# A change to a kernel

A Trainium2 kernel in raw Bass. Each change is traced through the code before it is run; then its result is given, and at the end why.

## The inputs

From the reference program:

~~~python
D_MODEL = 1024
BATCH = 1
SEQ = 256
DEPTH = 2
N_HEADS = 8
QK_NOPE_DIM = 128
QK_ROPE_DIM = 64
QK_DIM = QK_NOPE_DIM + QK_ROPE_DIM
V_HEAD_DIM = 128
Q_LORA_RANK = 384
KV_LORA_RANK = 256
ROPE_THETA = 10000.0
Q_BLOCK = 128
POOL_WINDOWS = (2, 4, 8, 16)
N_POOL_GROUPS = 4
POOL_GROUP_DIM = 128
POOL_DIM = N_POOL_GROUPS * POOL_GROUP_DIM
N_BRANCHES = 2
IN_DIM = POOL_DIM + Q_LORA_RANK + KV_LORA_RANK + QK_ROPE_DIM + N_BRANCHES * D_MODEL
SPLIT_POINTS = (POOL_DIM,
                POOL_DIM + Q_LORA_RANK,
                POOL_DIM + Q_LORA_RANK + KV_LORA_RANK,
                POOL_DIM + Q_LORA_RANK + KV_LORA_RANK + QK_ROPE_DIM)
D_FF = 2816
NORM_EPS = 1e-6
kernel_name = "macaron_gated_pool_mla_trunk"
_drawn_inputs = setup_inputs
def setup_inputs(seed: int = 0) -> dict:
    key = jax.random.key(seed)
    ks = jax.random.split(key, 24)
    f32 = jnp.float32
    def w(k, shape, fan_in):
        return jax.random.normal(k, shape, f32) * (fan_in ** -0.5)
    def gain(k, shape):
        return 1.0 + 0.02 * jax.random.normal(k, shape, f32)
    L, D = DEPTH, D_MODEL
    offsets = jax.random.randint(ks[1], (BATCH, 1), 0, 4096, dtype=jnp.int32)
    positions = offsets + jnp.arange(SEQ, dtype=jnp.int32)[None, :]
    return {
        "x": jax.random.normal(ks[0], (BATCH, SEQ, D), f32),
        "positions": positions,
        "norm_ffn1": gain(ks[2], (L, D)),
        "ffn1_up": w(ks[3], (L, D, 2 * D_FF), D),
        "ffn1_down": w(ks[4], (L, D_FF, D), D_FF),
        "norm_mix": gain(ks[5], (L, D)),
        "w_in": w(ks[6], (L, D, IN_DIM), D),
        "b_gate": 0.02 * jax.random.normal(ks[7], (L, N_BRANCHES * D), f32),
        "pool_maps": w(ks[8], (L, N_POOL_GROUPS, POOL_GROUP_DIM, POOL_GROUP_DIM), POOL_GROUP_DIM),
        "pool_scale": 1.0 + 0.1 * jax.random.normal(ks[9], (L, POOL_DIM), f32),
        "w_pool_proj": w(ks[10], (L, POOL_DIM, D), POOL_DIM),
        "q_latent_norm": gain(ks[11], (L, Q_LORA_RANK)),
        "w_uq": w(ks[12], (L, Q_LORA_RANK, N_HEADS * QK_DIM), Q_LORA_RANK),
        "kv_latent_norm": gain(ks[13], (L, KV_LORA_RANK)),
        "w_ukv": w(ks[14], (L, KV_LORA_RANK, N_HEADS * (QK_NOPE_DIM + V_HEAD_DIM)), KV_LORA_RANK),
        "w_attn_proj": w(ks[15], (L, N_HEADS * V_HEAD_DIM, D), N_HEADS * V_HEAD_DIM),
        "w_out": w(ks[16], (L, D, D), D),
        "norm_ffn2": gain(ks[17], (L, D)),
        "ffn2_up": w(ks[18], (L, D, 2 * D_FF), D),
        "ffn2_down": w(ks[19], (L, D_FF, D), D_FF),
        "final_norm": gain(ks[20], (D,)),
    }
def setup_inputs(seed=0):
    import zlib
    import numpy as np
    out = dict(_drawn_inputs(seed))
    spreads = {}
    factors = {'norm_ffn1': 4.667,
     'norm_mix': 4.07,
     'b_gate': 8.0,
     'q_latent_norm': 8.0,
     'kv_latent_norm': 8.0,
     'norm_ffn2': 5.67,
     'final_norm': 2.956}
    for name, (base, spread) in spreads.items():
        noise = np.random.default_rng([zlib.crc32(name.encode()), seed]).standard_normal(out[name].shape)
        drawn = base * np.exp(spread * noise) if base else spread * noise
        out[name] = __import__('jax').numpy.asarray(drawn.astype(out[name].dtype))
    for name, factor in factors.items():
        out[name] = (out[name] * factor).astype(out[name].dtype)
    return out
~~~

## The kernel

This version passes the check below. Parts that the changes do not touch are left out, as marked.

~~~python
import numpy as np
from contextlib import ExitStack
import concourse.bass as bass
from concourse import mybir
F32 = mybir.dt.float32
F32R = mybir.dt.float32r
I32 = mybir.dt.int32
ACT = mybir.ActivationFunctionType
ALU = mybir.AluOpType
AX = mybir.AxisListType
P = 128
S, D, DEPTH = 256, 1024, 2
TB = S // P
KD = D // P
HEADS, NOPE, ROPE, VD = 8, 128, 64, 128
QK = NOPE + ROPE
QR, KVR = 384, 256
# ... lines 18 to 21 left out
FF = 2816
# ... lines 23 to 27 left out
CH = 256
NCH = FF // CH
KCH = CH // P
GROUP = 2048
WARM, KEEP = 5, 3
RING = 3
N512 = 512
# ... lines 35 to 37 left out
QW = 2 * QK
FFN_GROUPS = 3 * NCH
M_Q, M_KV, M_POOL, M_G0, M_G1, M_G2, M_MAPS, M_G3 = 0, 2, 4, 6, 8, 10, 12, 13
M_PAIR = 15
M_PP = M_PAIR + 2 * PAIRS
M_AP = M_PP + 2
M_WO = M_AP + 4
MIX_GROUPS = M_WO + 4
MIX0 = FFN_GROUPS
# ... lines 47 to 52 stand in the diff
PI_LOW = float(np.nextafter(np.float32(np.pi), np.float32(0)))
ROT_STEPS = 4 + TB + 2 * 8 + 6
QN, QRO, KN, VV = range(4)
PART_ORDER = [(p, part) for p in range(2) for part in (QN, KN, VV, QRO)]
PART_ORDER += [(2, QN), (2, KN), (2, VV), (2, QRO), (3, QN), (3, KN), (3, QRO), (3, VV)]
GU_BANK, TR_BANK = 4, 6
NORM_T_BANK = ((6, 7), (0, 2))
MERGE_T_BANK = ((6, 7), (3, 1))
def shape_constants():
# ... lines 62 to 66 left out
    for g, w in enumerate(WINDOWS):
# ... lines 68 to 72 left out
    half = ROPE // 2
# ... lines 74 to 88 left out
class Event:
    def __init__(self, sem, per_layer, first=0):
        self.sem, self.per_layer, self.first = sem, per_layer, first
    def upto(self, layer, n):
        return layer * self.per_layer + (n + self.first)
def trunk(nc, x_in, positions, gains, ffn1_up, ffn1_down, w_in, b_gate, pool_maps, pool_scale,
          w_pool_proj, q_latent_norm, w_uq, kv_latent_norm, w_ukv, w_attn_proj, w_out,
          ffn2_up, ffn2_down, c_ident, c_causal, c_window, c_inv_count, c_rotary, out):
    with ExitStack() as ctx:
# ... lines 98 to 101 left out
        def event(name, per_layer, first=0):
            return Event(sem(name), per_layer, first)
        x = sb("x", [P, TB, D])
        xs = sb("xs", [P, TB, D])
        raw = sb("raw", [P, RING, GROUP])
        w_hi = sb("w_hi", [P, RING, GROUP], F32R)
        w_lo = sb("w_lo", [P, RING, GROUP], F32R)
        xT = sb("xT", [P, 2, KD, S], F32R)
        pair1 = sb("pair1", [P, 2, KD, S], F32R)
        small_T = sb("small_T", [P, 2, 4 * S], F32R)
        latT = sb("latT", [P, 2, 3 + 3, S], F32R)
        oT = sb("oT", [P, 2, HEADS, S], F32R)
# ... lines 114 to 116 left out
        scores = sb("scores", [P, 2, 3 * S])
# ... lines 118 to 123 left out
        rot = sb("rot", [P, 2 * S])
        pscale = sb("pscale", [P, DEPTH, PG])
        stat = sb("stat", [P, 32])
        psum = ctx.enter_context(nc.psum_tensor("psum", [P, 8, N512], F32))
        silu_sb = scores[:, 0, 0:TB * CH].rearrange("p (t n) -> p t n", t=TB)
# ... lines 129 to 134 stand in the diff
        kvlat_s = xs[:, 1, 0:TB * 3 * P].rearrange("p (t n) -> p t n", t=TB)
        rot_a = xs[:, 1, 3 * S:3 * S + TB * ROPE].rearrange("p (t n) -> p t n", t=TB)
        rot_b = xs[:, 1, 3 * S + TB * ROPE:3 * S + 2 * TB * ROPE].rearrange("p (t n) -> p t n", t=TB)
        qlT, kvT, krT = latT[:, :, 0:3, :], latT[:, :, 3:5, :], latT[:, :, 5, :]
        rot_f = rot[:, 0:S]
        rot_t = rot[:, S:2 * S].rearrange("p (t c n) -> p t c n", t=TB, c=2)
        def pair(p, part):
            if (p, part) == (2, VV):
                return oT[:, :, HEADS - 2:HEADS, :]
            buf = (xT, pair1)[p % 2]
# ... lines 145 to 164 left out
        loads_begun = sem("loads_begun")
        raw_landed = [sem(f"raw_landed{i}") for i in range(RING)]
# ... lines 167 to 178 left out
        w_hi_done = event("w_hi_done", GROUPS)
        w_lo_done = event("w_lo_done", GROUPS, RING)
        w_used = event("w_used", GROUPS, RING)
# ... lines 182 to 191 left out
        norm_lo = event("norm_lo", 3 * QUARTERS, QUARTERS)
        sq_done = event("sq_done", 3 * TB)
        ms_done = event("ms_done", 3 * TB)
        rstd_done = event("rstd_done", 3 * TB)
        gu_done = event("gu_done", 2 * NCH)
# ... lines 197 to 204 stand in the diff
        lat_ms = event("lat_ms", 2)
        lat_rstd, lat_scale = event("lat_rstd", 2), event("lat_scale", 2)
        lat_normed = event("lat_normed", 2)
        krot_step = event("krot_step", 4)
        lat_tr, lat_hi, lat_lo = event("lat_tr", 2 * TB), event("lat_hi", 2 * TB), event("lat_lo", 2 * TB)
# ... lines 210 to 224 left out
        ups, downs = (ffn1_up, ffn2_up), (ffn1_down, ffn2_down)
        def blk(t):
            return slice(t * P, (t + 1) * P)
        def flat(v, i):
            return v[:, i].rearrange("p a n -> p (a n)")
        def products(eng, L, ev, i, t, g):
            if t == 0:
                eng.wait_ge(ev.sem, ev.upto(L, i + 1))
            else:
                eng.wait_ge(w_used.sem, w_used.upto(L, g + 1))
# ... lines 235 to 240 left out
        def half(h):
            return slice(h * N512, (h + 1) * N512)
        def part_count(p, part):
            return PART_ORDER.index((p, part)) + 1
        def y_ready(eng, L, s, h, t):
            n = TB * h + t
            if s != 2:
                g = FFN_GROUPS if s == 1 else GROUPS
                if n == 3:
                    eng.wait_ge(w_used.sem, w_used.upto(L, g))
                else:
                    eng.wait_ge(y_done.sem, y_done.upto(L, (0 if s == 1 else 5) + n + 1))
            elif t == 0:
                eng.wait_ge(y_done.sem, y_done.upto(L, 3 + h + 1))
            else:
                eng.wait_ge(w_used.sem, w_used.upto(L, MIX0 + M_WO + 2 * h + 2))
# ... lines 257 to 263 stand in the diff
            return xs[:, p % 2, half(1)]
        def part_products(eng, L, p, part):
            products(eng, L, part_done, 2 * p + part // 2, part % 2, MIX0 + M_PAIR + 2 * p + part // 2)
        def banks(b):
            return psum[:, b:b + 2, :].rearrange("p b n -> p (b n)")
        def mix_source(m, L):
# ... lines 270 to 277 left out
            for c, m0 in enumerate((M_G0, M_G1, M_G2, M_G3)):
# ... lines 279 to 292 left out
        def split_pieces(m):
# ... lines 294 to 301 left out
            def src(a, b):
# ... lines 303 to 306 left out
            return [(dst(0, NOPE), src(0, NOPE)), (dst(2 * NOPE, ROPE), src(NOPE, QK))]
        block = ctx.enter_context(nc.Block())
        @block.sync
        def _(sp):
            def load(L, q, r, src, dst=None):
                if dst is None:
                    k, n = src.shape[1:]
                    dst = raw[:, r, 0:k * n].rearrange("p (k n) -> p k n", k=k)
                sp.wait_ge(w_lo_done.sem, w_lo_done.upto(L, RING * q + r + 1 - RING))
                sp.sem_inc(loads_begun, 1)
                sp.dma_start(dst, src).then_inc(raw_landed[r], 16)
            def load_up(L, f, q, r, j, a):
                src = ups[f][L, a * 4 * P:(a + 1) * 4 * P, :].rearrange("(k p) (u n) -> p k u n", p=P, u=2)
# ... lines 320 to 325 stand in the diff
                src = ups[0][0, a * 4 * P:(a + 1) * 4 * P, :].rearrange("(k p) (u n) -> p k u n", p=P, u=2)
                dst = raw[:, a, :].rearrange("p (k u n) -> p k u n", k=4, u=2)
                for k in range(4):
                    sp.dma_start(dst[:, k], src[:, k, :, 0:CH]).then_inc(first_landed[a][k], 16)
            def ffn(L, f):
                q0 = f * FFN2_0 // RING
                if L == 0 and f == 0:
                    load_first(0)
                    for t in range(TB):
                        sp.dma_start(x[:, t, half(1)], x_in[0, blk(t), half(1)]).then_inc(x_landed[1][t], 16)
                    load_first(1)
# ... lines 337 to 353 stand in the diff
                ffn(L, 0)
                for m in range(MIX_GROUPS):
                    load(L, (MIX0 + m) // RING, m % RING, mix_source(m, L))
                ffn(L, 1)
            out_v = out.rearrange("b (t p) d -> p (b t) d", p=P)
            for t in range(TB):
                for h in range(2):
                    sp.wait_ge(out_rows[h], t + 1)
                    sp.dma_start(out_v[:, t, half(h)], xs[:, t, half(h)]).then_inc(out_landed, 16)
            sp.wait_ge(out_landed, 16 * TB * 2)
        @block.gpsimd
        def _(pool):
            def broadcast(dst, src, landed):
                return pool.dma_start(dst, src.to_broadcast(list(dst.shape))).then_inc(landed, 16)
# ... lines 368 to 370 left out
            def load_tables():
                pool.wait_ge(act_done.sem, act_done.upto(0, 4 * TB))
# ... lines 373 to 381 left out
            def rsqrt(dst, src, width, done):
                return pool.tensor_tensor(dst, src, half_neg[:, 0:width], ALU.pow).then_inc(done.sem, 1)
# ... lines 384 to 399 left out
            def rotary_angles():
# ... lines 401 to 404 left out
                for t in range(TB):
                    cols = slice(S + t * P, S + (t + 1) * P)
# ... lines 407 to 441 left out
            def rest(L):
# ... lines 443 to 482 left out
        def _(act):
            def split(L, q, r, m=None, twos=0):
                per_layer = GROUPS // RING + 2 * UPS[r]
                act.wait_ge(raw_landed[r], (L * per_layer + q + 1 + twos - (2 if r < 2 else 0)) * 16)
                act.wait_ge(w_used.sem, w_used.upto(L, RING * q + r + 1 - RING))
                for dst, src in split_pieces(m):
                    last = act.activation(dst(w_hi[:, r, :]), src(raw[:, r, :]), ACT.Copy)
                last.then_inc(w_hi_done.sem, 1)
# ... lines 491 to 495 left out
            def first_norm(h, t):
# ... lines 497 to 500 left out
                act.activation(xT[:, 0, 4 * h:4 * h + 4, blk(t)], first_x(h, t), ACT.Copy).then_inc(norm_hi.sem, 1)
# ... lines 502 to 508 left out
            def begin():
                act.sem_inc(w_hi_done.sem, 1)
                act.wait_ge(gain_turned, 1)
                act.activation(gain_T, psum[:, 1, 0:KD], ACT.Copy).then_inc(gain_kept, 1)
# ... lines 513 to 531 left out
            def high(L, after, n, dst, src, done):
                act.wait_ge(after.sem, after.upto(L, n))
                act.activation(dst, src, ACT.Copy).then_inc(done.sem, 1)
# ... lines 535 to 541 left out
            def norm_one(L, s, h, t):
                high(L, norm_tr, quarter(s, h, t), xT[:, 0, 4 * h:4 * h + 4, blk(t)],
                     tr_view(NORM_T_BANK[h][t]), norm_hi)
            def norm(L, s, h):
                for t in range(TB):
                    norm_one(L, s, h, t)
            def rstd(t):
                return stat[:, NRS + t:NRS + t + 1]
            def silu(L, f, j):
# ... lines 551 to 577 stand in the diff
                    split(L + 1, 0, 0, None, 1)
                hidden(L, f, j)
            def operands(L, p, which):
                for part in which:
                    src = psum[:, 2 + part, :]
                    if part == QRO:
                        high(L, rope_done, p + 1, flat(pair(p, part), 0), rope_rows(p), part_hi)
# ... lines 585 to 588 left out
                    act.activation(flat(pair(p, part), 0), src, ACT.Copy).then_inc(part_hi.sem, 1)
# ... lines 590 to 596 left out
            def softmax(L, p):
# ... lines 598 to 600 left out
                for i, (cols, bank) in enumerate(zip(ROWS, (6, 6, 7, 7))):
                    n = cols.stop - cols.start
                    src = psum[:, bank, (i % 2) * n:(i % 2 + 1) * n]
# ... lines 604 to 615 left out
            def latent_squares(L, i):
                done, m, bank, dst, n = ((q_done, M_Q, 4, qlat_s, QR), (kv_done, M_KV, 2, kvlat_s, KVR))[i]
# ... lines 618 to 750 left out
        def _(dve):
            def mul_add(dst, a, c, b):
                return dve.scalar_tensor_tensor(out=dst, in0=a, scalar=c, in1=b, op0=ALU.mult, op1=ALU.add)
            def times(dst, a, b):
                return dve.tensor_tensor(dst, a, b, ALU.mult)
            def minus(dst, a, b):
                return dve.tensor_tensor(dst, a, b, ALU.subtract)
            def split(L, q, r, m=None):
                dve.wait_ge(w_hi_done.sem, w_hi_done.upto(L, RING * q + r + 1))
                for dst, src in split_pieces(m):
                    last = minus(dst(w_lo[:, r, :]), src(raw[:, r, :]), dst(w_hi[:, r, :].bitcast(F32)))
                last.then_inc(w_lo_done.sem, 1)
# ... lines 763 to 767 left out
            def low(L, high_done, n, dst, src, hi, done):
                dve.wait_ge(high_done.sem, high_done.upto(L, n))
                minus(dst, src, hi.bitcast(F32)).then_inc(done.sem, 1)
# ... lines 771 to 787 left out
            def rstd(t):
                return stat[:, NRS + t:NRS + t + 1]
# ... lines 790 to 866 left out
            def last_rows():
                dve.wait_ge(gain_landed, DEPTH * 3 * 16)
                for t in range(TB):
                    for h in range(2):
# ... lines 871 to 873 left out
                        else:
                            dve.wait_ge(w_used.sem, w_used.upto(DEPTH - 1, GROUPS))
                        mul_add(x[:, t, half(h)], psum[:, 2 * t + h, :], 0.5, x[:, t, half(h)]).then_inc(final_x, 1)
# ... lines 877 to 881 left out
                times(xs[:, 1, half(1)], x[:, 1, half(1)], gain[:, half(1)]).then_inc(final_last, 1)
# ... lines 883 to 885 left out
                dve.tensor_scalar(xs[:, 1, half(1)], xs[:, 1, half(1)], rstd(1), None, ALU.mult).then_inc(out_rows[1], 1)
            def final_mean(t):
                part, ms = stat[:, LMS + t:LMS + t + 1], stat[:, NMS + t:NMS + t + 1]
                dve.wait_ge(final_sq, 2 * t + 2)
                dve.tensor_scalar(part, stat[:, LSQ + 2 * t:LSQ + 2 * t + 1], 1.0 / D, EPS,
                                  ALU.mult, ALU.add).then_inc(final_part, 1)
                dve.wait_ge(final_part, t + 1)
                mul_add(ms, stat[:, LSQ + 2 * t + 1:LSQ + 2 * t + 2], 1.0 / D, part).then_inc(final_ms, 1)
            def final_scale(t, h):
                dve.wait_ge(final_rstd, t + 1)
                dve.scalar_tensor_tensor(out=xs[:, t, half(h)], in0=x[:, t, half(h)], scalar=rstd(t),
                                         in1=gain[:, half(h)], op0=ALU.mult, op1=ALU.mult).then_inc(out_rows[h], 1)
            def into_ffn2(L):
# ... lines 899 to 906 left out
                update(L, 2, 1, 1)
                norm_low(L, 2, 1, 0)
                split(L, FFN2_0 // RING, 2)
                norm_low(L, 2, 1, 1)
# ... lines 911 to 943 stand in the diff
                    dve.wait_ge(bias_landed, (L + 1) * 16 * TB)
                    products(dve, L, gate_done, c, t, MIX0 + (M_G0, M_G1, M_G2, M_G3)[c] + 1)
                    mul_add(g, psum[:, t, :], rstd(t), g).then_inc(gate_biased.sem, 1)
            def latent_norm(L, i):
                bank, dst, n, g0 = ((4, qlat_s, QR, 0), (2, kvlat_s, KVR, QR))[i]
                dve.wait_ge(lat_scale.sem, lat_scale.upto(L, i + 1))
                dve.wait_ge(latg_landed, (L + 1) * 32)
                for t in range(TB):
                    c = LRS + 2 * i + t
                    last = dve.scalar_tensor_tensor(out=dst[:, t, 0:n], in0=psum[:, bank + t, 0:n],
                                                    scalar=stat[:, c:c + 1], in1=lat_gain[:, g0:g0 + n],
                                                    op0=ALU.mult, op1=ALU.mult)
                last.then_inc(lat_normed.sem, 1)
            def latent_mean_squares(L, i):
                n = (QR, KVR)[i]
                dve.wait_ge(lat_sq.sem, lat_sq.upto(L, 2 * i + 2))
                dve.tensor_scalar(stat[:, LMS + 2 * i:LMS + 2 * i + 2], stat[:, LSQ + 2 * i:LSQ + 2 * i + 2],
                                  1.0 / n, EPS, ALU.mult, ALU.add).then_inc(lat_ms.sem, 1)
            def rotate_key(L):
# ... lines 963 to 973 left out
                dve.tensor_tensor(k, rot_a, rot_b, ALU.add).then_inc(krot_step.sem, 1)
# ... lines 975 to 984 left out
            def pool_scale_rows(L, i):
                products(dve, L, pool_done, 0, i, MIX0 + M_MAPS)
                src = banks(6)
# ... lines 988 to 992 left out
                else:
                    scale = pscale[:, bass.ds(L, 1), :].rearrange("p l g -> p (l g)")
# ... lines 995 to 1001 left out
            def operands(L, p, which):
                for part in which:
                    src = psum[:, 2 + part, :]
                    if part == QRO:
                        src = rope_rows(p)
                    low(L, part_hi, part_count(p, part), flat(pair(p, part), 1), src, flat(pair(p, part), 0), part_lo)
            def scale(L, p):
# ... lines 1009 to 1015 left out
            def maxima(L, p):
# ... lines 1017 to 1020 left out
                for i, (bank, n) in enumerate(((6, S), (6, S), (7, P), (7, P))):
                    src = psum[:, bank, (i % 2) * n:(i % 2 + 1) * n]
# ... lines 1023 to 1037 left out
            def gate_b(L, n):
                for t in range(TB):
                    cols = slice(n * N512, (n + 1) * N512)
# ... lines 1041 to 1147 left out
        def _(pe):
            def passes(dst, a_hi, a_lo, b_hi, b_lo, first, last):
                nc.tensor.matmul(dst, a_hi, b_hi, start=first, stop=False)
                nc.tensor.matmul(dst, a_hi, b_lo, start=False, stop=False)
                return nc.tensor.matmul(dst, a_lo, b_hi, start=False, stop=last)
            def wait(ev, L, n):
                pe.wait_ge(ev.sem, ev.upto(L, n))
            def weights(L, q, r):
                wait(w_lo_done, L, RING * q + r + 1)
                return w_hi[:, r, :], w_lo[:, r, :]
# ... lines 1158 to 1165 left out
            def turn_norm(L, s, h, t):
                if h:
                    wait(normed_late[t], L, s)
                else:
                    wait(normed, L, normed_count(s, t))
                tiles(psum[:, NORM_T_BANK[h][t], :], xs[:, t, half(h)], 4, norm_tr)
            def turn_merged(L, h, t):
                wait(merged, L, TB * h + t + 1)
                tiles(psum[:, MERGE_T_BANK[h][t], :], xs[:, t, half(h)], 4, mrg_tr)
            def project(w, width, bank, a, stat_T, halves, done=None, before=None, piece=None):
                hi, lo = w
                for t in range(TB):
                    if before is not None:
                        before(t)
                    for k in range(4):
                        if piece is not None and t == 0:
                            piece(k)
                        cols = slice(k * width, (k + 1) * width)
                        last = passes(psum[:, bank[t], 0:width], stat_T[:, 0, 4 * a + k, blk(t)],
                                      stat_T[:, 1, 4 * a + k, blk(t)], hi[:, cols], lo[:, cols],
                                      first=(a == 0 and k == 0), last=(a == halves - 1 and k == 3))
                    if t == 0 and done is not None:
                        last.then_inc(done.sem, 1)
                last.then_inc(w_used.sem, 1)
            def first_product(L, s, w0, w1, width, bank, done, piece=(None, None)):
                def first_half(t):
                    if t == 1:
                        turn_norm(L, s, 1, 0)
                    wait(norm_lo, L, quarter(s, 0, t))
# ... lines 1195 to 1198 left out
                project(w, width, bank, 1, xT, 2, done, before=lambda t: wait(norm_lo, L, quarter(s, 1, t)), piece=piece[1])
            def turn_first(h, t):
                pe.wait_ge(x_landed[h][t], 16)
                tiles(psum[:, NORM_T_BANK[h][t], :], x[:, t, half(h)], 4, norm_tr)
            def whole_products(bank):
                for t in range(TB):
                    if t == 1:
                        turn_first(1, 0)
                    wait(normed, 0, t + 1 - TB)
                    for k in range(4):
                        if t == 0:
                            pe.wait_ge(first_landed[0][k], 16)
                        if k == 2:
                            turn_first(t, 1)
                        last = nc.tensor.matmul(psum[:, bank[t], :], first_x(0, t)[:, k, :],
                                                raw[:, 0, k * N512:(k + 1) * N512], start=(k == 0), stop=False)
# ... lines 1215 to 1231 stand in the diff
                        between(i)
                    for k in range(KCH):
# ... lines 1234 to 1244 stand in the diff
                if f == 0 and L == 0:
                    whole_products(gu)
                    def next_piece(k):
                        if k < 3:
                            pe.wait_ge(first_lo, k + 1)
                        else:
                            wait(w_lo_done, 0, 2)
                    project((w_hi[:, 1, :], w_lo[:, 1, :]), N512, gu, 1, xT, 2, gu_done,
                            before=lambda t: wait(norm_lo, 0, quarter(0, 1, t)), piece=next_piece)
                elif f == 0:
# ... lines 1255 to 1277 stand in the diff
                    down(L, f, q0 + NCH - 1, 2, NCH - 1, turn_next)
                    turn_norm(L, 2 * f + 1, 0, 1)
            def free(L, p, part):
                if p and part == QRO:
                    wait(rope_in, L, p)
                elif p:
                    wait(part_lo, L, part_count(p - 1, part))
            def pair_queries(L, p):
                hi, lo = mix_weights(L, M_PAIR + 2 * p)
                for part, tile0, count in ((QN, 0, 2), (QRO, 2, 1)):
                    free(L, p, part)
                    for i in range(count):
                        for k in range(3):
                            cols = slice(k * QW + (tile0 + i) * P, k * QW + (tile0 + i + 1) * P)
                            last = passes(psum[:, 2 + part, i * S:(i + 1) * S], hi[:, cols], lo[:, cols],
# ... lines 1293 to 1295 left out
                last.then_inc(w_used.sem, 1)
            def pair_keys(L, p):
                hi, lo = mix_weights(L, M_PAIR + 2 * p + 1)
                free(L, p, KN)
                for i in range(2):
                    for k in range(2):
                        cols = slice(k * N512 + i * 2 * P, k * N512 + i * 2 * P + P)
# ... lines 1303 to 1313 left out
                last.then_inc(w_used.sem, 1)
            def pair_scores(L, p):
                wait(part_lo, L, part_count(p, QRO))
                if p:
                    wait(exp_done, L, p)
                else:
                    wait(pool_scaled, L, 2)
                q, qr, k = pair(p, QN), pair(p, QRO), pair(p, KN)
                for t, bank, n in ((1, 6, S), (0, 7, P)):
                    for i in range(2):
                        dst = psum[:, bank, i * n:(i + 1) * n]
                        passes(dst, q[:, 0, i, blk(t)], q[:, 1, i, blk(t)], k[:, 0, i, 0:n], k[:, 1, i, 0:n],
                               first=True, last=False)
                        last = passes(dst, qr[:, 0, i, blk(t)], qr[:, 1, i, blk(t)], krT[:, 0, 0:n], krT[:, 1, 0:n],
                                      first=False, last=True)
# ... lines 1329 to 1352 left out
            def latent(L, i):
                bank, src = ((4, qlat_s), (2, kvlat_s))[i]
# ... lines 1355 to 1370 left out
            def pool_mix(L):
                hi, lo = mix_weights(L, M_MAPS)
# ... lines 1373 to 1486 left out
~~~

## The check

Each version is built for the chip and then run in the instruction-level simulator with its race detector on. The run must end, and the outputs must be finite and agree with the reference within bounds. A version can fail by a data race, a semaphore race, a deadlock, NaN or inf, wrong values, a read of memory that it has not written, or a refusal by the build. The simulator fills memory that was never written with NaN and refuses most reads of bytes that still belong to an earlier tile.

## Change 1, to the kernel above

~~~diff
--- before.py
+++ after.py
@@ -47,6 +47,15 @@
 FFN2_0 = FFN_GROUPS + MIX_GROUPS
 GROUPS = 2 * FFN_GROUPS + MIX_GROUPS
 UPS = (NCH, 1, NCH - 1)
+SEVEN = NCH - 2
+A11, A21, A12, A22, S1, S3, S2, S4 = range(8)
+B11, B12, B21, B22 = range(4)
+T1, T3, T2, T4 = range(4)
+PLAIN, SUMS = 0, 1
+FIRST = ((A11, PLAIN, B11, 4), (A12, PLAIN, B21, 0))
+SECOND = ((S4, PLAIN, B22, 1), (S1, SUMS, T1, 5), (S3, SUMS, T3, 7))
+THIRD = ((S2, SUMS, T2, 6), (A22, SUMS, T4, 2))
+WORK_BANK = 3
 assert GROUPS % RING == 0 and FFN2_0 % RING == 0 and FFN_GROUPS % RING == 0
 ROUND = 1.5 * 2.0 ** 23
 TWO_PI = (6.28125, float(np.float32(0.0019350051879882812)), 3.0199159819344e-07)
@@ -129,6 +138,10 @@
         act_sb = scores[:, 1, 0:TB * CH].rearrange("p (t n) -> p t n", t=TB)
         tmp = scores[:, :, :].rearrange("p a n -> p (a n)")[:, 0:PG * S]
         poolT = oT[:, :, 0:PG, :]
+        tsum = xs[:, :, :].rearrange("p a n -> p (a n)")
+        tsum_hi, tsum_lo = (oT[:, i, :, :].rearrange("p a n -> p (a n)") for i in range(2))
+        m1, u2, u3 = (tsum[:, i * N512:(i + 1) * N512] for i in range(3))
+        hidT, hid_sums = scores[:, :, 2 * S:3 * S], rot[:, :].rearrange("p (a n) -> p a n", a=2)
         mixT = xp[:, :, :].rearrange("p s (g t) -> p s g t", g=PG)
         xpt = xp[:, :, :].rearrange("p s (t n) -> p s t n", t=TB)
         qlat_s = xs[:, 0, 0:TB * QR].rearrange("p (t n) -> p t n", t=TB)
@@ -197,8 +210,16 @@
         silu_done = event("silu_done", 2 * NCH * TB)
         act_done = event("act_done", 2 * NCH * TB)
         hid_tr = event("hid_tr", 2 * NCH)
-        hid_hi = event("hid_hi", 2 * NCH)
-        hid_lo = event("hid_lo", 2 * NCH)
+        hid_hi = event("hid_hi", 2)
+        hid_lo = event("hid_lo", 2)
+        hid_copied = event("hid_copied", 2 * (SEVEN + 1))
+        plainA_hi, plainA_lo = event("plainA_hi", 2 * (SEVEN + 1)), event("plainA_lo", 2 * (SEVEN + 1))
+        sumA_step = event("sumA_step", 2 * 3 * SEVEN)
+        sumA_hi, sumA_lo = event("sumA_hi", 2 * SEVEN), event("sumA_lo", 2 * SEVEN)
+        plainB_hi, plainB_lo = event("plainB_hi", 2 * SEVEN), event("plainB_lo", 2 * SEVEN)
+        sumB_step = event("sumB_step", 2 * 3 * SEVEN)
+        sumB_hi, sumB_lo = event("sumB_hi", 2 * 2 * SEVEN), event("sumB_lo", 2 * 2 * SEVEN)
+        m1_copied, joined = event("m1_copied", 2), event("joined", 2 * 8)
         y_done = event("y_done", 3 + 2 + 3)
         q_done, kv_done, xp_done = event("q_done", 1), event("kv_done", 1), event("xp_done", 1)
         lat_sq = event("lat_sq", 2 * TB)
@@ -257,7 +278,19 @@
         def tr_view(bank):
             return psum[:, bank, :].rearrange("p (k n) -> p k n", k=4)
         def hid_cols(j):
-            return slice(KCH * S, 2 * KCH * S) if isinstance(j, int) and j == NCH - 1 else slice(0, KCH * S)
+            return slice(KCH * S, 2 * KCH * S) if j == NCH - 1 else slice(0, KCH * S)
+        def gu_bank(j, t):
+            if not isinstance(j, int) or 2 <= j < NCH - 1:
+                return WORK_BANK
+            return {0: (4, 5), 1: (WORK_BANK, 7), NCH - 1: (WORK_BANK, 4)}[j][t]
+        def tr_bank(j):
+            return TR_BANK if isinstance(j, int) and j in (0, NCH - 1) else WORK_BANK
+        def quad(v, i):
+            return v[:, i * N512:(i + 1) * N512]
+        def hid_tile(v, i):
+            return v[:, i % 4 // 2, i % 2 * P:(i % 2 + 1) * P]
+        def two(v):
+            return v.rearrange("p (a n) -> p a n", a=2)
         def gu_group(f, j):
             return f * FFN2_0 + (1 if isinstance(j, int) and j == 0 else 3 * j)
         def rope_rows(p):
@@ -320,6 +353,11 @@
                 dst = raw[:, r, :].rearrange("p (k u n) -> p k u n", k=4, u=2)
                 load(L, q, r, src[:, :, 0, bass.ds(j * CH, CH)], dst[:, :, 0, :])
                 sp.dma_start(dst[:, :, 1, :], src[:, :, 1, bass.ds(j * CH, CH)]).then_inc(raw_landed[r], 16)
+            def load_seven(L, f, q, j):
+                sp.wait_ge(sumB_step.sem, sumB_step.upto(L, (f * SEVEN + j - 1) * 3 + 3))
+                sp.sem_inc(loads_begun, 1)
+                sp.dma_start(raw[:, 1, :].rearrange("p (k n) -> p k n", k=KCH),
+                             downs[f][L, bass.ds(j * CH, CH), :].rearrange("(k p) n -> p k n", p=P)).then_inc(raw_landed[1], 16)
             def load_down(L, f, q, r, j):
                 load(L, q, r, downs[f][L, bass.ds(j * CH, CH), :].rearrange("(k p) n -> p k n", p=P))
             def load_first(a):
@@ -337,17 +375,15 @@
                 else:
                     load_up(L, f, q0, 0, 0, 0)
                     load_up(L, f, q0, 1, 0, 1)
-                begun = 1
+                load_up(L, f, q0, 2, 1, 0)
                 if L == 0 and f == 0:
-                    begun = 2
-                    load_up(L, f, q0, 2, 1, 0)
                     sp.wait_ge(whole_done, 1)
-                    load_up(L, f, q0 + 1, 0, 1, 1)
-                    load_down(L, f, q0 + 1, 1, 0)
-                with nc.sync.Fori(begun, NCH) as j:
+                load_up(L, f, q0 + 1, 0, 1, 1)
+                load_down(L, f, q0 + 1, 1, 0)
+                with nc.sync.Fori(2, NCH) as j:
                     load_up(L, f, q0 + j - 1, 2, j, 0)
                     load_up(L, f, q0 + j, 0, j, 1)
-                    load_down(L, f, q0 + j, 1, j - 1)
+                    load_seven(L, f, q0 + j, j - 1)
                 load_down(L, f, q0 + NCH - 1, 2, NCH - 1)
             sp.dma_start(first_gain, gains[0:1, :].rearrange("o (k n) -> (o k) n", k=KD)).then_inc(gain_row_landed, 16)
             for L in range(DEPTH):
@@ -551,27 +587,67 @@
                 if isinstance(j, int) and j == 0:
                     act.wait_ge(rstd_done.sem, rstd_done.upto(L, 2 * TB * f + TB))
                 for t in range(TB):
-                    products(act, L, gu_done, f * NCH + j, t, gu_group(f, j))
-                    act.activation(silu_sb[:, t, :], psum[:, GU_BANK + t, 0:CH], ACT.Silu,
-                                   scale=rstd(t)).then_inc(silu_done.sem, 1)
+                    silu_rows(L, f, j, t)
+            def silu_rows(L, f, j, t):
+                products(act, L, gu_done, f * NCH + j, t, gu_group(f, j))
+                act.activation(silu_sb[:, t, :], psum[:, gu_bank(j, t), 0:CH], ACT.Silu,
+                               scale=rstd(t)).then_inc(silu_done.sem, 1)
             def hidden(L, f, j):
                 high(L, hid_tr, f * NCH + j + 1, small_T[:, 0, hid_cols(j)], psum[:, TR_BANK, :], hid_hi)
+            def copy_hidden(L, f, j):
+                if not (isinstance(j, int) and j == 0):
+                    act.wait_ge(plainA_lo.sem, plainA_lo.upto(L, f * (SEVEN + 1) + j))
+                high(L, hid_tr, f * NCH + j + 1, hidT, two(psum[:, tr_bank(j), :]), hid_copied)
+            def plainA(L, f, d):
+                if not (isinstance(d, int) and d == 0):
+                    act.wait_ge(w_used.sem, w_used.upto(L, RING * (f * FFN2_0 // RING + d) + 2))
+                high(L, hid_copied, f * (SEVEN + 1) + d + 1, two(small_T[:, 0, 0:N512]), hidT, plainA_hi)
+            def sumA(L, f, d):
+                high(L, sumA_step, (f * SEVEN + d) * 3 + 3, two(small_T[:, 0, N512:2 * N512]), hid_sums, sumA_hi)
+            def plainB(L, f, d):
+                q = f * FFN2_0 // RING + d + 1
+                act.wait_ge(raw_landed[1], (L * (GROUPS // RING + 2 * UPS[1]) + q - 1 + (f + 1) * UPS[1]) * 16)
+                act.wait_ge(w_used.sem, w_used.upto(L, RING * q + 2 - RING))
+                act.activation(quad(w_hi[:, 1, :], B11), quad(raw[:, 1, :], B11), ACT.Copy)
+                act.activation(w_hi[:, 1, B21 * N512:], raw[:, 1, B21 * N512:], ACT.Copy).then_inc(plainB_hi.sem, 1)
+            def sumB(L, f, d):
+                for i, steps in enumerate((1, 3)):
+                    cols = slice(2 * i * N512, 2 * (i + 1) * N512)
+                    act.wait_ge(sumB_step.sem, sumB_step.upto(L, (f * SEVEN + d) * 3 + steps))
+                    last = act.activation(tsum_hi[:, cols], tsum[:, cols], ACT.Copy)
+                    last.then_inc(sumB_hi.sem, 1)
+                act.sem_inc(w_hi_done.sem, 1)
             def ffn(L, f):
                 q0 = f * FFN2_0 // RING
                 u0, u2 = f * UPS[0], f * UPS[2]
                 silu(L, f, 0)
                 split(L, q0 + 1, 0, None, u0 + 2)
-                with nc.scalar.Fori(1, NCH - 1) as j:
-                    split(L, q0 + j, 1, None, (f + 1) * UPS[1])
-                    hidden(L, f, j - 1)
+                plainB(L, f, 0)
+                copy_hidden(L, f, 0)
+                plainA(L, f, 0)
+                sumB(L, f, 0)
+                sumA(L, f, 0)
+                split(L, q0 + 1, 2, None, u2 + 2)
+                silu(L, f, 1)
+                split(L, q0 + 2, 0, None, u0 + 3)
+                copy_hidden(L, f, 1)
+                with nc.scalar.Fori(2, NCH - 1) as j:
+                    plainA(L, f, j - 1)
+                    plainB(L, f, j - 1)
+                    sumA(L, f, j - 1)
+                    silu_rows(L, f, j, 0)
+                    sumB(L, f, j - 1)
                     split(L, q0 + j, 2, None, u2 + j + 1)
-                    silu(L, f, j)
+                    silu_rows(L, f, j, 1)
                     split(L, q0 + j + 1, 0, None, u0 + j + 2)
+                    copy_hidden(L, f, j)
                 j = NCH - 1
+                plainA(L, f, SEVEN)
+                high(L, plainA_hi, f * (SEVEN + 1) + SEVEN + 1, m1, psum[:, 4, :], m1_copied)
                 split(L, q0 + j, 1, None, (f + 1) * UPS[1])
-                hidden(L, f, j - 1)
+                silu_rows(L, f, j, 0)
                 split(L, q0 + j, 2, None, u2 + UPS[2])
-                silu(L, f, j)
+                silu_rows(L, f, j, 1)
                 if f == 0:
                     split_mix(L, 0)
                 elif L < DEPTH - 1:
@@ -911,33 +987,118 @@
                 mean_squares(L, 2)
             def hidden_product(L, f, j):
                 for t in range(TB):
-                    n = (f * NCH + j) * TB + t + 1
-                    dve.wait_ge(silu_done.sem, silu_done.upto(L, n))
-                    dve.scalar_tensor_tensor(out=act_sb[:, t, :], in0=psum[:, GU_BANK + t, CH:2 * CH], scalar=rstd(t),
-                                             in1=silu_sb[:, t, :], op0=ALU.mult, op1=ALU.mult).then_inc(act_done.sem, 1)
+                    hidden_rows(L, f, j, t)
+            def hidden_rows(L, f, j, t):
+                n = (f * NCH + j) * TB + t + 1
+                dve.wait_ge(silu_done.sem, silu_done.upto(L, n))
+                dve.scalar_tensor_tensor(out=act_sb[:, t, :], in0=psum[:, gu_bank(j, t), CH:2 * CH], scalar=rstd(t),
+                                         in1=silu_sb[:, t, :], op0=ALU.mult, op1=ALU.mult).then_inc(act_done.sem, 1)
             def hidden(L, f, j):
-                low(L, hid_hi, f * NCH + j + 1, small_T[:, 1, hid_cols(j)], psum[:, TR_BANK, :],
+                low(L, hid_hi, f + 1, small_T[:, 1, hid_cols(j)], psum[:, TR_BANK, :],
                     small_T[:, 0, hid_cols(j)], hid_lo)
+            def half_split(L, q, r, i):
+                if i == 0:
+                    dve.wait_ge(w_hi_done.sem, w_hi_done.upto(L, RING * q + r + 1))
+                cols = slice(i * GROUP // 2, (i + 1) * GROUP // 2)
+                last = minus(w_lo[:, r, cols], raw[:, r, cols], w_hi[:, r, cols].bitcast(F32))
+                if i:
+                    last.then_inc(w_lo_done.sem, 1)
+            def plainA(L, f, d):
+                low(L, plainA_hi, f * (SEVEN + 1) + d + 1, two(small_T[:, 1, 0:N512]), hidT,
+                    two(small_T[:, 0, 0:N512]), plainA_lo)
+            def addA(L, f, d):
+                n = (f * SEVEN + d) * 3
+                tile = lambda i: hid_tile(hidT if i < 4 else hid_sums, i)
+                dve.wait_ge(hid_copied.sem, hid_copied.upto(L, f * (SEVEN + 1) + d + 1))
+                if not (isinstance(d, int) and d == 0):
+                    dve.wait_ge(sumA_lo.sem, sumA_lo.upto(L, f * SEVEN + d))
+                dve.tensor_tensor(tile(S1), tile(A21), tile(A22), ALU.add)
+                minus(tile(S3), tile(A11), tile(A21)).then_inc(sumA_step.sem, 1)
+                dve.wait_ge(sumA_step.sem, sumA_step.upto(L, n + 1))
+                minus(tile(S2), tile(S1), tile(A11)).then_inc(sumA_step.sem, 1)
+                dve.wait_ge(sumA_step.sem, sumA_step.upto(L, n + 2))
+                minus(tile(S4), tile(A12), tile(S2)).then_inc(sumA_step.sem, 1)
+            def sumA(L, f, d):
+                low(L, sumA_hi, f * SEVEN + d + 1, two(small_T[:, 1, N512:2 * N512]), hid_sums,
+                    two(small_T[:, 0, N512:2 * N512]), sumA_lo)
+            def plainB(L, f, d):
+                dve.wait_ge(plainB_hi.sem, plainB_hi.upto(L, f * SEVEN + d + 1))
+                minus(quad(w_lo[:, 1, :], B11), quad(raw[:, 1, :], B11), quad(w_hi[:, 1, :], B11).bitcast(F32))
+                rest = slice(B21 * N512, GROUP)
+                minus(w_lo[:, 1, rest], raw[:, 1, rest], w_hi[:, 1, rest].bitcast(F32)).then_inc(plainB_lo.sem, 1)
+            def addB(L, f, d):
+                n = (f * SEVEN + d) * 3
+                b = raw[:, 1, :].rearrange("p (k c n) -> p k c n", k=2, c=2)
+                dve.wait_ge(plainB_hi.sem, plainB_hi.upto(L, f * SEVEN + d + 1))
+                if not (isinstance(d, int) and d == 0):
+                    dve.wait_ge(sumB_lo.sem, sumB_lo.upto(L, (f * SEVEN + d) * 2))
+                minus(tsum[:, 0:2 * N512].rearrange("p (c n) -> p c n", c=2), b[:, :, 1, :],
+                      b[:, 0, :, :]).then_inc(sumB_step.sem, 1)
+                dve.wait_ge(sumB_step.sem, sumB_step.upto(L, n + 1))
+                minus(quad(tsum, T2), b[:, 1, 1, :], quad(tsum, T1)).then_inc(sumB_step.sem, 1)
+                dve.wait_ge(sumB_step.sem, sumB_step.upto(L, n + 2))
+                minus(quad(tsum, T4), b[:, 1, 0, :], quad(tsum, T2)).then_inc(sumB_step.sem, 1)
+            def sumB(L, f, d):
+                for i in range(2):
+                    cols = slice(2 * i * N512, 2 * (i + 1) * N512)
+                    dve.wait_ge(sumB_hi.sem, sumB_hi.upto(L, (f * SEVEN + d) * 2 + i + 1))
+                    minus(tsum_lo[:, cols], tsum[:, cols], tsum_hi[:, cols].bitcast(F32)).then_inc(sumB_lo.sem, 1)
+                dve.wait_ge(sumB_lo.sem, sumB_lo.upto(L, (f * SEVEN + d) * 2 + 2))
+                dve.sem_inc(w_lo_done.sem, 1)
+            def into_x(L, f, n, t, h, src, after):
+                dve.wait_ge(joined.sem, joined.upto(L, 8 * f + after))
+                mul_add(x[:, t, half(h)], src, 0.5, x[:, t, half(h)]).then_inc(joined.sem, 1)
+            def join_first(L, f):
+                dve.wait_ge(w_used.sem, w_used.upto(L, RING * (f * FFN2_0 // RING + SEVEN) + 2))
+                dve.wait_ge(m1_copied.sem, m1_copied.upto(L, f + 1))
+                into_x(L, f, 1, 0, 0, m1, 0)
+                dve.tensor_tensor(u2, psum[:, 6, :], m1, ALU.add).then_inc(joined.sem, 1)
+                dve.wait_ge(joined.sem, joined.upto(L, 8 * f + 2))
+                dve.tensor_tensor(u3, psum[:, 7, :], u2, ALU.add).then_inc(joined.sem, 1)
+                into_x(L, f, 4, 0, 1, u2, 2)
+            def join_second(L, f):
+                into_x(L, f, 5, 1, 0, u3, 3)
+                into_x(L, f, 6, 0, 1, psum[:, 5, :], 4)
+                into_x(L, f, 7, 1, 1, u3, 3)
+                into_x(L, f, 8, 1, 1, psum[:, 5, :], 7)
             def ffn(L, f):
                 q0 = f * FFN2_0 // RING
                 hidden_product(L, f, 0)
                 split(L, q0 + 1, 0)
-                with nc.vector.Fori(1, NCH - 1) as j:
-                    split(L, q0 + j, 1)
-                    hidden(L, f, j - 1)
-                    split(L, q0 + j, 2)
-                    hidden_product(L, f, j)
+                plainB(L, f, 0)
+                addB(L, f, 0)
+                addA(L, f, 0)
+                plainA(L, f, 0)
+                sumB(L, f, 0)
+                sumA(L, f, 0)
+                hidden_product(L, f, 1)
+                split(L, q0 + 1, 2)
+                split(L, q0 + 2, 0)
+                with nc.vector.Fori(2, NCH - 1) as j:
+                    addA(L, f, j - 1)
+                    plainA(L, f, j - 1)
+                    plainB(L, f, j - 1)
+                    sumA(L, f, j - 1)
+                    hidden_rows(L, f, j, 0)
+                    addB(L, f, j - 1)
+                    sumB(L, f, j - 1)
+                    half_split(L, q0 + j, 2, 0)
+                    hidden_rows(L, f, j, 1)
+                    half_split(L, q0 + j, 2, 1)
                     split(L, q0 + j + 1, 0)
                 j = NCH - 1
+                plainA(L, f, SEVEN)
+                join_first(L, f)
+                hidden_rows(L, f, j, 0)
                 split(L, q0 + j, 1)
-                hidden(L, f, j - 1)
+                join_second(L, f)
+                hidden_rows(L, f, j, 1)
                 split(L, q0 + j, 2)
-                hidden_product(L, f, j)
+                hidden(L, f, j)
                 if f == 0:
                     split_mix(L, 0)
                 elif L < DEPTH - 1:
                     split(L + 1, 0, 0)
-                hidden(L, f, j)
             def gate(L, c):
                 for t in range(TB):
                     g = gates[:, t, c * N512:(c + 1) * N512]
@@ -1215,17 +1376,21 @@
                 last.then_inc(whole_done, 1)
                 nc.tensor.sem_inc(w_used.sem, 1)
             def turn_hidden(L, f, j):
-                for t in range(TB):
-                    wait(act_done, L, (f * NCH + j) * TB + t + 1)
+                wait(act_done, L, (f * NCH + j) * TB + TB)
+                for t in range(TB):
                     for k in range(KCH):
-                        last = nc.tensor.transpose(psum[:, TR_BANK, k * S + t * P:k * S + (t + 1) * P],
+                        last = nc.tensor.transpose(psum[:, tr_bank(j), k * S + t * P:k * S + (t + 1) * P],
                                                    act_sb[:, t, k * P:(k + 1) * P], ident[:, :])
                 last.then_inc(hid_tr.sem, 1)
             def down(L, f, q, r, j, between=None):
                 hi, lo = weights(L, q, r)
                 at = hid_cols(j).start
-                wait(hid_lo, L, f * NCH + j + 1)
-                first, final = isinstance(j, int) and j == 0, isinstance(j, int) and j == NCH - 1
+                final = j == NCH - 1
+                if final:
+                    wait(hid_lo, L, f + 1)
+                else:
+                    wait(plainA_lo, L, (f + 1) * (SEVEN + 1))
+                    wait(act_done, L, (f * NCH + NCH - 1) * TB + 1)
                 order = [(t, n) for n in range(2) for t in range(TB)] if final and not (f and L == DEPTH - 1) else [(t, n) for t in range(TB) for n in range(2)]
                 for i, (t, n) in enumerate(order):
                     if i and between is not None:
@@ -1234,11 +1399,31 @@
                         cols = slice(k * D + n * N512, k * D + (n + 1) * N512)
                         tile = slice(at + k * S + t * P, at + k * S + (t + 1) * P)
                         last = passes(psum[:, 2 * t + n, :], small_T[:, 0, tile], small_T[:, 1, tile],
-                                      hi[:, cols], lo[:, cols], first=(first and k == 0),
+                                      hi[:, cols], lo[:, cols], first=(not final and (t, n, k) == (1, 1, 0)),
                                       last=(final and k == KCH - 1))
                     if final and i < 3:
                         last.then_inc(y_done.sem, 1)
                 last.then_inc(w_used.sem, 1)
+            def seven(d, which):
+                for a, kind, b, bank in which:
+                    hi, lo = ((w_hi[:, 1, :], w_lo[:, 1, :]), (tsum_hi, tsum_lo))[kind]
+                    tile = slice(a * P, (a + 1) * P)
+                    last = passes(psum[:, bank, :], small_T[:, 0, tile], small_T[:, 1, tile], quad(hi, b), quad(lo, b),
+                                  first=(isinstance(d, int) and d == 0),
+                                  last=(isinstance(d, int) and d == SEVEN - 1 and bank >= 4))
+                return last
+            def up_rows(L, f, j, t):
+                q0 = f * FFN2_0 // RING
+                for a, (q, r) in enumerate(((q0 + j - 1, 2), (q0 + j, 0))):
+                    hi, lo = weights(L, q, r)
+                    for k in range(4):
+                        cols = slice(k * N512, (k + 1) * N512)
+                        last = passes(psum[:, gu_bank(j, t), :], xT[:, 0, 4 * a + k, blk(t)], xT[:, 1, 4 * a + k, blk(t)],
+                                      hi[:, cols], lo[:, cols], first=(a == 0 and k == 0), last=(a == 1 and k == 3))
+                    if t:
+                        last.then_inc(w_used.sem, 1)
+                if t == 0:
+                    last.then_inc(gu_done.sem, 1)
             def ffn(L, f):
                 q0 = f * FFN2_0 // RING
                 gu = (GU_BANK, GU_BANK + 1)
@@ -1255,23 +1440,53 @@
                     first_product(L, 0, lambda: weights(L, 0, 0), lambda: weights(L, 0, 1), N512, gu, gu_done)
                 else:
                     first_product(L, 2, lambda: weights(L, q0, 0), lambda: weights(L, q0, 1), N512, gu, gu_done)
-                def chunk(j, between=None):
-                    w = weights(L, q0 + j - 1, 2)
-                    project(w, N512, gu, 0, xT, 2,
-                            before=lambda t: wait(act_done, L, (f * NCH + j - 1) * TB + t + 1))
-                    turn_hidden(L, f, j - 1)
-                    project(weights(L, q0 + j, 0), N512, gu, 1, xT, 2, gu_done)
-                    down(L, f, q0 + j, 1, j - 1, between)
+                def second_chunk():
+                    banks = (gu_bank(1, 0), gu_bank(1, 1))
+                    project(weights(L, q0, 2), N512, banks, 0, xT, 2)
+                    turn_hidden(L, f, 0)
+                    project(weights(L, q0 + 1, 0), N512, banks, 1, xT, 2, gu_done)
+                    wait(plainA_lo, L, f * (SEVEN + 1) + 1)
+                    wait(plainB_lo, L, f * SEVEN + 1)
+                    seven(0, FIRST)
+                    wait(sumA_lo, L, f * SEVEN + 1)
+                    wait(w_lo_done, L, RING * (q0 + 1) + 2)
+                    wait(act_done, L, (f * NCH + 1) * TB + TB)
+                    seven(0, SECOND)
+                    turn_hidden(L, f, 1)
+                    seven(0, THIRD).then_inc(w_used.sem, 1)
+                def chunk(j):
+                    d = j - 1
+                    wait(hid_copied, L, f * (SEVEN + 1) + d + 1)
+                    up_rows(L, f, j, 0)
+                    wait(plainA_lo, L, f * (SEVEN + 1) + d + 1)
+                    wait(plainB_lo, L, f * SEVEN + d + 1)
+                    seven(d, FIRST)
+                    wait(act_done, L, (f * NCH + j) * TB + 1)
+                    up_rows(L, f, j, 1)
+                    wait(sumA_lo, L, f * SEVEN + d + 1)
+                    wait(w_lo_done, L, RING * (q0 + j) + 2)
+                    seven(d, SECOND)
+                    turn_hidden(L, f, j)
+                    seven(d, THIRD).then_inc(w_used.sem, 1)
+                def last_chunk():
+                    j = NCH - 1
+                    wait(hid_copied, L, (f + 1) * (SEVEN + 1))
+                    up_rows(L, f, j, 0)
+                    wait(m1_copied, L, f + 1)
+                    up_rows(L, f, j, 1)
+                    wait(joined, L, 8 * f + 2)
+                    down(L, f, q0 + j, 1, j - 1, turn_last)
                 def turn_last(i):
                     if i == 2:
                         turn_hidden(L, f, NCH - 1)
                 def turn_next(i):
                     if i == 3:
                         turn_norm(L, 2 * f + 1, 0, 0)
-                chunk(1)
-                with nc.tensor.Fori(2, NCH - 1) as j:
+                second_chunk()
+                with nc.tensor.Fori(2, NCH - 2) as j:
                     chunk(j)
-                chunk(NCH - 1, turn_last)
+                chunk(NCH - 2)
+                last_chunk()
                 if f and L == DEPTH - 1:
                     down(L, f, q0 + NCH - 1, 2, NCH - 1)
                 else:
~~~

### Trace

1. Hunks in order.
 - Constants: SEVEN = 9 (NCH = 11), tile indices, and tables FIRST/SECOND/THIRD assigning seven products to banks 4, 0, 1, 5, 7, 6, 2. WORK_BANK = 3.
 - Views: `tsum` over `xs`; `tsum_hi/lo` over `oT`; `m1,u2,u3` over `tsum`; `hidT` over `scores[:, :, 512:768]`; `hid_sums` over `rot`.
 - Events: new plain/sum/joined semaphores; `hid_hi`/`hid_lo` shrink to 2 per layer.
 - Helpers: `gu_bank`, `tr_bank`, `quad`, `hid_tile`, `two`.
 - Sync: `load_seven`, reordered loads.
 - Scalar: `copy_hidden`, `plainA`, `sumA`, `plainB`, `sumB`, new loop.
 - Vector: matching low parts, `addA`, `addB`, joins.
 - Tensor: `seven`, `up_rows`, `second_chunk`, `chunk`, `last_chunk`, changed `down`.
 - GpSimd: no hunk.

2. Is the algebra right? S1=A21+A22, S3=A11-A21, S2=S1-A11, S4=A12-S2. `b[:, :, 1, :]` minus `b[:, 0, :, :]` gives T1=B12-B11 and T3=B22-B12; T2=B22-T1; the stored T4 is B21-T2. Banks: 4 = A11B11, 0 = A12B21, 1 = S4B22, 5 = S1T1, 7 = S3T3, 6 = S2T2, 2 = A22(B21-T2). The joins add M1 to x[0,0], u2+M5 to x[0,1], u3 to x[1,0], and u3+M5 to x[1,1]. These are the Winograd forms with the sign of T4 absorbed. `hid_tile` maps A21 to k=0, t=1, as in the transposed layout. Correct.

3. Trip counts. `second_chunk` does d=0; `Fori(2, 9)` gives j=2..8, d=1..7; `chunk(9)` gives d=8. `last_chunk` handles ordinary down 9, then `ffn` issues down 10. Scalar and Vector loops run j=2..9, d=1..8, with d=0 before. All agree on nine.

4. Does `load_seven` wait for its own consumer? It is called with `j - 1`, so for loop j=2 its argument is 1 and it waits for `(0+1-1)*3+3 = 3`, the last addB step of d=0. At j=10 the argument is 9 and the wait is 27, after d=8. No cycle, and raw slot 1 has been read by then, since DVE's plainB precedes addB.

5. Counts on w_used. After second_chunk: groups 0..4, five uses. In chunk(2), `up_rows(..., 1)` adds groups 5 and 6, so the count is 7; silu for t=1 waits on gu_group+1 = 7. THIRD makes 8, and `plainA` with d=2 waits for 3*2+2 = 8. At d=9 the wait is 29, after the THIRD of chunk(9). These agree.

6. Could the bare `act.sem_inc(w_hi_done.sem, 1)` overtake an earlier split's increment? Scalar first waits for sumB_step. DVE reaches addB only after its split of the preceding group waited on w_hi_done, so that increment has arrived. DVE's own bare increment follows `sumB_lo`, the last completion of a later FIFO instruction. Closed.

7. PSUM. Bank 4 holds chunk 0's t=0 row; FIRST at d=0 waits for plainA_lo, hence the copy, transpose and act_done. Bank 7 holds chunk 1's t=1 row; SECOND waits for `act_done` at 4. Bank 6 is copied before THIRD. In chunk(2), bank 3 goes row 0, `act_done` 5, row 1, `act_done` 6, transpose, then `hid_copied` in chunk(3). In the tail, bank 4 is rewritten only after m1_copied, bank 6 only after `joined` 2. Bank 3 gets start at `(t, n, k) == (1, 1, 0)`, after act_done of chunk 10 row 0. No bank has two open groups.

8. Does the moved DVE `hidden` before `split_mix` deadlock? Scalar performs its mix split before hidden, and that split needs raw_landed and w_used of an already used group. The load into raw 0 needs a w_lo_done already given. It does not depend on DVE's later split. Closed.

9. `scores` overlaps: silu_sb and act_sb end at column 512 and hidT starts there. copy_hidden for j waits for plainA_lo at f*10+j, and addA precedes plainA on DVE, so old hidT is fully read. silu_sb reuse follows hid_tr. small_T and tsum_hi are overwritten only after w_used. Closed.

10. `tsum` over `xs`: plainB waits until first_product's second weight slot is used, which follows PE's transposes of xs. addB at d waits for sumB_lo of d-1. `m1` lands after all tsum reads of d=8. The join chain 1..8 orders its reads and writes. Closed on printed lines.

11. `hid_sums` over `rot`. The buffer's other names are `rot_f = rot[:, 0:S]` and `rot_t = rot[:, S:2 * S]` shaped (t, c, n) with n=64: names and shapes of the rotary tables. Who fills them, and when? GpSimd has `load_tables()` waiting on `act_done.upto(0, 4 * TB)`, a wait naming layer 0 only, and then `rotary_angles()`, which takes no layer, unlike nearly every per-layer helper. Its columns `slice(S + t * P, S + (t + 1) * P)` have exactly the extent of rot_t for each t. This reads as a one-time build, beginning after act_done 8, four chunks into the first FFN. The table-writing lines themselves are left out.

12. What orders this against addA? `minus(tile(S3), ...)` writes rot on DVE for d=0..8 in every FFN, waiting only on hid_copied, sumA_lo and its own steps. In layer 0 FFN1, act_done 8 is the end of chunk 3, so d=3..8 still lie ahead. No new wait on a rotary event stands before addA, and GpSimd gained no wait for sumA_lo. If the angles are formed in rot at that point, DVE's and GpSimd's accesses to rot are unordered. The engines run independently apart from semaphores (the Trainium skill, The Big Picture), so this is a real overlap.

13. If the build instead ends in the mix phase of layer 0, the FFN2 trips of layer 0 still write S1..S4 over rot. A one-time table would then be garbage for layer 1's `rotate_key` and pair rotations, giving finite wrong values. Only a rebuild in each layer after FFN1 would escape both, and the layerless signature speaks against it. The diff saves rot nowhere.

14. Weighing. Algebra, counts, banks and the tail close. The fault is `hid_sums` in the rotary buffer. The unordered overlap in layer 0's first FFN comes first, because the table work is released at act_done 8 while addA continues; wrong values in layer 1 are the second candidate. The omitted table-writing lines leave some doubt. The forecast is a data race on `rot`.

Verdict before the run: it fails with a data race (chance of passing: 27 in 100).

### Result

The version passed the check.

## Why change 1 passed

A near version failed with a data race:

~~~text
PsumBankConflict: PSUM bank conflict (core 0): DVE READ(psum) and the earlier Activation READ(psum) both use PSUM bank 4, partitions 0-31, and nothing orders them: the earlier instruction is Activation instruction #123 and engine DVE is only synchronized with Activation instructions through #122.
Prior Instruction I-918 : ACT Activation wait:S[plainA_hi]>=10 out=[dt.float32@xs_set:[[2048, 128], [1, 512]]] in=[dt.float32@psum_set+2048:[[4096, 128], [1, 512]], 0, 1, 0] func=ActivationFunctionType.Copy  update:S[m1_copied]++1
[cut]
~~~

From that version to this one:

~~~diff
--- before.py
+++ after.py
@@ -1051,6 +1051,6 @@
             def join_first(L, f):
                 dve.wait_ge(w_used.sem, w_used.upto(L, RING * (f * FFN2_0 // RING + SEVEN) + 2))
-                into_x(L, f, 1, 0, 0, psum[:, 4, :], 0)
                 dve.wait_ge(m1_copied.sem, m1_copied.upto(L, f + 1))
+                into_x(L, f, 1, 0, 0, m1, 0)
                 dve.tensor_tensor(u2, psum[:, 6, :], m1, ALU.add).then_inc(joined.sem, 1)
                 dve.wait_ge(joined.sem, joined.upto(L, 8 * f + 2))
@@ -1473,6 +1473,7 @@
                     wait(hid_copied, L, (f + 1) * (SEVEN + 1))
                     up_rows(L, f, j, 0)
+                    wait(m1_copied, L, f + 1)
+                    up_rows(L, f, j, 1)
                     wait(joined, L, 8 * f + 2)
-                    up_rows(L, f, j, 1)
                     down(L, f, q0 + j, 1, j - 1, turn_last)
                 def turn_last(i):
~~~

The riskiest place on the evidence is bank 4 in the tail. It holds the product A11·B11 after nine trips, and both ScalarE and VectorE need it.

ScalarE copies it out: `high(L, plainA_hi, ..., m1, psum[:, 4, :], m1_copied)`. In this version VectorE first executes `dve.wait_ge(m1_copied.sem, m1_copied.upto(L, f + 1))` and then reads only the SBUF copy, `into_x(L, f, 1, 0, 0, m1, 0)`. ScalarE is therefore the bank's only reader there. The bank is complete, because ScalarE's preceding `plainA(L, f, SEVEN)` waits for 29 uses at f=0. TensorE overwrites it only after `wait(m1_copied, L, f + 1)`.

The near version read `psum[:, 4, :]` in `into_x` before that wait. Its message names exactly this pair: a DVE read of bank 4 and Activation instruction #123, I-918, which waits `plainA_hi>=10` and updates `m1_copied`.

The deciding rule is in both the message and the Trainium skill's PSUM page: two engines may not access one bank and quadrant together, reads against reads included. That page reports status 1004 and wrong data for such pairs. Whether the near version collides on a chip was not run.

The trace in hindsight. Steps 11 to 14 went wrong. Step 11 took the columns of `rotary_angles()`, `slice(S + t * P, S + (t + 1) * P)`, to lie in `rot`. Step 12 then placed it beside `addA`, and step 13 added stale tables in layer 1. The printed `load_tables` wait on `act_done` fixes when table loading may begin; it names neither `rot` nor the call to `rotary_angles()`. No printed line gave the conflicting pair, so those lines supported a question, not a finding. The passing run shows neither predicted fault; the exact protection of `rot` is not shown.

Step 7 said bank 4 "is rewritten only after m1_copied", which is right for TensorE, but it never asked whether VectorE and ScalarE both read that bank. `join_first` answers it: the wait comes first and the operand is `m1`. The counts in steps 4, 5 and 7 hold.

To carry over. When a change lets two engines consume one finished PSUM bank, list the readers as well as the writers and find the wait between them; a suspected overlap in a reused SBUF buffer needs both accesses and a missing order between them before it becomes a finding.
